# A change to a kernel

A Trainium2 kernel in raw Bass. Each change is traced through the code before it is run; then its result is given, and at the end why.

## The inputs

From the reference program:

~~~python
D_MODEL = 2048
BATCH = 1
SEQ = 256
DEPTH = 1
DEC_BATCH = 8
DEC_SEQ = 8
PAST_LEN = 2048
PAGE_SIZE = 128
HEAD_DIM = 64
ATTN_WIDTH = D_MODEL // 2
N_HEADS_A = ATTN_WIDTH // HEAD_DIM
N_KV_HEADS = 4
GQA = N_HEADS_A // N_KV_HEADS
KV_WIDTH = N_KV_HEADS * HEAD_DIM
CMP_BLOCK = 32
CMP_STRIDE = 16
SEL_BLOCK = 64
SEL_TOPK = 16
WINDOW = 512
SEL_Q_BLOCK = 32
WIN_Q_BLOCK = 128
NUM_BUCKETS = 32
MAX_DISTANCE = 128
SSM_WIDTH = D_MODEL // 4
SSM_GROUP = 16
SSM_GROUPS = SSM_WIDTH // SSM_GROUP
SSM_STATE = 64
GMLP_WIDTH = D_MODEL // 4
GMLP_GROUPS = 4
GMLP_GROUP_DIM = GMLP_WIDTH // GMLP_GROUPS
CHUNK = 128
MIX_WIDTH = ATTN_WIDTH + SSM_WIDTH + GMLP_WIDTH
IN_SPLITS = (ATTN_WIDTH, 6 * KV_WIDTH, 3 * N_HEADS_A, SSM_WIDTH, GMLP_WIDTH, GMLP_WIDTH)
IN_WIDTH = ATTN_WIDTH + 6 * KV_WIDTH + 3 * N_HEADS_A + SSM_WIDTH + 2 * GMLP_WIDTH
MOE_GROUPS = 4
EXPERTS_PER_GROUP = 4
N_EXPERTS = MOE_GROUPS * EXPERTS_PER_GROUP
INNER_TOP_K = 2
D_EXPERT = D_MODEL // 4
EPS = 1e-6
~~~

The reference program's inputs, by name, type and shape:

~~~text
x_prompt: float32 [1, 256, 2048]
x_sample: float32 [8, 8, 2048]
cache_kv_cmp: float32 [160, 1, 128, 4, 2, 64]
cache_kv_sel: float32 [160, 1, 128, 4, 2, 64]
cache_kv_win: float32 [8, 1, 512, 4, 2, 64]
state_ssm_re: float32 [8, 1, 32, 64]
state_ssm_im: float32 [8, 1, 32, 64]
page_table: int32 [8, 16]
rel_bias: float32 [32, 16]
norm_mix: float32 [1, 2048]
w_in: float32 [1, 2048, 4144]
qk_norm: float32 [1, 4, 64]
cmp_pos: float32 [1, 2, 32, 64]
cmp_w1: float32 [1, 2, 2048, 64]
cmp_w2: float32 [1, 2, 64, 64]
ssm_a_re: float32 [1, 32, 64]
ssm_a_im: float32 [1, 32, 64]
ssm_log_dt: float32 [1, 32]
ssm_b_re: float32 [1, 32, 64, 16]
ssm_b_im: float32 [1, 32, 64, 16]
ssm_c_re: float32 [1, 32, 16, 64]
ssm_c_im: float32 [1, 32, 16, 64]
ssm_d: float32 [1, 512]
ssm_glu_w: float32 [1, 512, 512]
ssm_glu_b: float32 [1, 512]
gmlp_norm: float32 [1, 512]
gmlp_ws: float32 [1, 4, 128, 128]
gmlp_bs: float32 [1, 4, 128]
out_norm: float32 [1, 2048]
w_out: float32 [1, 2048, 2048]
norm_ffn: float32 [1, 2048]
router_group_w: float32 [1, 2048, 4]
router_group_b: float32 [1, 4]
router_expert_w: float32 [1, 4, 2048, 4]
router_expert_b: float32 [1, 4, 4]
expert_w1: float32 [1, 16, 2048, 512]
expert_w3: float32 [1, 16, 2048, 512]
expert_w2: float32 [1, 16, 512, 2048]
~~~

## The kernel

This version passes the check below. Parts that the changes do not touch are left out, as marked.

~~~python
from contextlib import ExitStack
import numpy as np
import concourse.bass as bass
from concourse import mybir
F32 = mybir.dt.float32
F32R = mybir.dt.float32r
I32 = mybir.dt.int32
ALU = mybir.AluOpType
ACT = mybir.ActivationFunctionType
AX_X = mybir.AxisListType.X
P = 128
D = 2048
KT = D // P
SEQ, NB, NS = 256, 8, 8
NTS = NB * NS
# ... lines 16 to 21 left out
HD, NQ, NKV, G = 64, 16, 4, 4
AW, KVW = 1024, 256
WIN = 512
SELB, TOPK = 64, 16
NBLK = (PAST + NS + SELB - 1) // SELB
NC_S = (PAST - 32) // 16 + 1
NC_P = (SEQ - 32) // 16 + 1
IN_W = 4144
O_Q, O_KV, O_GATE, O_U, O_UG, O_VG = 0, 1024, 2560, 2608, 3120, 3632
SCALE = HD ** -0.5
# ... lines 32 to 43 left out
def constants():
# ... lines 45 to 47 left out
    c["ident"] = np.eye(P, dtype=f)
# ... lines 49 to 93 left out
def view(ap, *dims):
    return bass.AP(ap.tensor, ap.offset, [list(ap.ap[0])] + [list(d) for d in dims])
# ... lines 96 to 104 left out
    def wait(self, n=None):
# ... lines 106 to 118 left out
def split_turned_act(act, jobs, tmp, sems, high_T):
    turned, stored, high, low = sems
    for n, (t, k0) in enumerate(jobs):
# ... lines 122 to 125 left out
def split_turned_dve(dve, jobs, bank, tmp, gain, sems, high_T, low_T):
# ... lines 127 to 132 left out
    for n, (t, k0) in enumerate(jobs):
# ... lines 134 to 141 left out
def phase_norm_in(nc, m, io):
    with ExitStack() as ctx:
# ... lines 144 to 150 left out
        tps = ctx.enter_context(nc.psum_tensor("norm_tps", [P, 4, 512], F32))
# ... lines 152 to 160 left out
        C = m.const
# ... lines 162 to 204 left out
        def _(pe):
            pe.wait_ge(const_in, 16)
            pe.wait_ge(feat_in, 16 * len(FEAT))
            pe.transpose(tps[:, 0, :NFEAT], frow[:], C("ident")[:NFEAT, :NFEAT]).then_inc(feat_turned, 1)
            for n in range(12):
# ... lines 210 to 214 left out
                for j in range(4):
                    k = 4 * q + j
                    mm = pe.transpose(tps[:, n % 2 + 1, j * P:j * P + r], h[:r, t, k * P:(k + 1) * P],
                                      C("ident")[:r, :r])
# ... lines 219 to 273 left out
def stream_act(act, z, copy_out):
# ... lines 275 to 278 left out
    act.sem_inc(z.used, 4)
# ... lines 280 to 285 left out
def phase_project(nc, m, io):
    with ExitStack() as ctx:
# ... lines 288 to 306 left out
        def _(dve):
# ... lines 308 to 314 left out
            dve.sem_inc(free_v, 2)
            stream_dve(dve, z, copy_out)
        @block.scalar
        def _(act):
# ... lines 319 to 321 left out
            act.sem_inc(free_a, 2)
# ... lines 323 to 344 left out
class Sequence:
    def __init__(self, s, m):
# ... lines 347 to 360 left out
        else:
            self.kc, self.vc = m.kc_p[:], m.vc_p[:]
def phase_compress(nc, m, io):
    kv_flat = NKV * 2 * HD
    with ExitStack() as ctx:
        sb = lambda n, sh: ctx.enter_context(nc.sbuf_tensor(n, sh, F32))
        psm = lambda n, sh: ctx.enter_context(nc.psum_tensor(n, sh, F32))
# ... lines 368 to 373 left out
        tps, zps, kps, vps = psm("cmp_tps", [P, 4, 512]), psm("cmp_zps", [P, 2, 512]), psm("cmp_kps", [P, 512]), psm("cmp_vps", [P, 512])
        n_ = lambda n: m.sem("cmp_" + n)
# ... lines 376 to 413 left out
        def _(pe):
# ... lines 415 to 418 left out
            def turn(q, kv):
                for g in range(q.tiles):
                    out = bank(q.first[kv] + g)
                    for c in range(4):
                        h, j = divmod(4 * g + c, q.tiles)
                        pair = q.pages[:, j, (h * 2 + kv) * P:(h * 2 + kv + 1) * P]
                        mm = pe.transpose(out[:, c * P:(c + 1) * P], pair, m.const("by_pair"))
                    mm.then_inc(turned, 1)
            def turn_heads(q, t):
                r = ROWS[t]
                pe.wait_ge(pairs_ready, t + 1)
                for g in range(4):
                    out = bank(q.heads + g)
                    for c in range(3):
                        mm = pe.transpose(out[:, c * P:c * P + r], view(hw[:r, 2 * (3 * g + c), :], (1, P)), m.const("ident")[:r, :r])
# ... lines 434 to 457 left out
            def key_sums(s, q):
                pe.wait_ge(squared, s + 1)
                pe.matmul(kps[:, :2 * q.blocks], m.const("half_ones"), ksq[:, :2 * q.blocks], start=True, stop=True).then_inc(sum_made, 1)
            pe.wait_ge(m.cmp_w_in, 16 * 8)
            for lo, hi in ((0, 512), (512, LB)):
                mm = pe.matmul(zps[:NQ, lo // 512, :hi - lo], m.tab[:], m.const("bias_onehot")[:, lo:hi], start=True, stop=True)
# ... lines 464 to 473 left out
            for s, q in enumerate(seqs):
# ... lines 475 to 497 left out
        def store_heads(eng, copy, q, t, me, sem):
            for g in range(4):
                n = q.heads + g
                if n % 2 == me:
                    eng.wait_ge(turned, n + 1)
                    copy(m.qkT[:, 3 * g:3 * g + 3, t * P:t * P + ROWS[t]], view(tps[:, n % 4, :], (P, 3), (1, ROWS[t]))).then_inc(sem, 1)
        @block.vector
        def _(dve):
# ... lines 506 to 537 left out
            def head_pairs(t):
# ... lines 539 to 548 left out
                for p in range(2):
                    v.mark(dve.tensor_tensor(view(hw[:r, 8 * p, :], (HD, 2), (2 * HD, G), (1, HD)),
                                             view(m.proj[:r, t, O_Q + p * 512:], (G * HD, 2), (HD, G), (1, HD)),
                                             view(m.qkg[:r, 0, :], (0, 2), (0, G), (1, HD)), ALU.mult))
                v.link(dve.tensor_tensor(view(hw[:r, NQ, :], (KVW, 2), (HD, NKV), (1, HD)), k, gain_k, ALU.mult))
                v.link(dve.tensor_tensor(k, k, gain_k, ALU.mult))
                dve.sem_inc(pairs_ready, 1)
            dve.wait_ge(bias_done, 1)
            dve.tensor_copy(brow, view(zps[:NQ, 0, :], (1, LB))).then_inc(brow_ready, 1)
            dve.wait_ge(pos_done, 1)
            dve.tensor_copy(posb[:], kps[:, 0:1]).then_inc(pos_ready, 1)
            for s, q in enumerate(seqs):
                store_turned(dve, dve.tensor_copy, q, 0, 0, stored_v)
                if s == 1:
                    head_squares(0)
                if s == 2:
                    head_squares(2)
                add_halves(s, q, 0)
                if s:
                    keys(s - 1, seqs[s - 1])
                if s in HEADS_IN:
                    store_heads(dve, dve.tensor_copy, q, HEADS_IN.index(s), 0, stored_v)
                store_turned(dve, dve.tensor_copy, q, 1, 0, stored_v)
                if s:
                    norm_keys(s - 1, seqs[s - 1])
                if s == 1:
                    head_squares(1)
                if s + 1 in HEADS_IN:
                    head_pairs(HEADS_IN.index(s + 1))
                add_halves(s, q, 1)
            keys(NB, seqs[NB])
            norm_keys(NB, seqs[NB])
        @block.scalar
        def _(act):
            def move_half(s, q, kv):
                act.wait_ge(halves, 2 * s + kv + 1)
                if s:
                    act.wait_ge(summed, 2 * s - 1 + kv)
                act.copy(late[rows[kv], :NKV * q.hb], zps[late_rows[kv], kv, :NKV * q.hb]).then_inc(moved, 1)
            def gelus(s, q):
                act.wait_ge(summed, 2 * s + 2)
                if s:
                    act.wait_ge(made, s)
                act.activation(gel[:, :NKV * q.blocks], pre[:, :NKV * q.blocks], ACT.Gelu_apprx_tanh, bias=posb[:]).then_inc(gelu, 1)
            def values(s, q):
                act.wait_ge(made, s + 1)
                act.copy(q.vc, vps[:q.blocks, :KVW]).then_inc(v_stored, 1)
            def root(s, q):
                n = 2 * q.blocks
                act.wait_ge(sum_made, s + 1)
                if s:
                    act.wait_ge(k_step, 2 * s)
                act.activation(kinv[:, :n], kps[:, :n], ACT.Sqrt, bias=m.eps[:], scale=1.0 / HD).then_inc(rooted, 1)
            def head_root(t):
                r = ROWS[t]
                act.wait_ge(head_sum, t + 1)
                act.activation(rms[:r, t, :], ssq[:r, t, :], ACT.Sqrt, bias=m.eps[:r, :], scale=1.0 / HD).then_inc(head_rooted, 1)
            act.wait_ge(pos_ready, 1)
            for s, q in enumerate(seqs):
                store_turned(act, act.copy, q, 0, 1, stored_a)
                if s:
                    gelus(s - 1, seqs[s - 1])
                move_half(s, q, 0)
                if s:
                    values(s - 1, seqs[s - 1])
                if s in HEADS_IN:
                    store_heads(act, act.copy, q, HEADS_IN.index(s), 1, stored_a)
                store_turned(act, act.copy, q, 1, 1, stored_a)
                if s:
                    root(s - 1, seqs[s - 1])
                if s == 2:
                    for t in range(3):
                        head_root(t)
                move_half(s, q, 1)
                if s == 6:
                    for t in range(3):
                        r = ROWS[2 - t]
                        g = m.proj[:r, 2 - t, O_GATE:O_GATE + 48]
                        act.activation(g, g, ACT.Sigmoid)
            gelus(NB, seqs[NB])
            values(NB, seqs[NB])
            root(NB, seqs[NB])
def phase_prompt_attention(nc, m, io):
    steps = [(t, h) for t in range(2) for h in range(NKV)]
    kv_flat = NKV * 2 * HD
    with ExitStack() as ctx:
        sb = lambda n, sh: ctx.enter_context(nc.sbuf_tensor(n, sh, F32))
        lg = [sb(f"pa_logits{u}", [P, 2, G, 2 * P]) for u in range(2)]
        lc = [sb(f"pa_logits_cmp{u}", [P, G, 16]) for u in range(2)]
        mx, nmx = sb("pa_max", [P, 12]), [sb(f"pa_neg_max{u}", [P, 12]) for u in range(2)]
        den = [sb(f"pa_den{u}", [P, 12]) for u in range(2)]
        rden, ok, fac = sb("pa_rden", [P, 12]), sb("pa_any_key", [P, 4]), sb("pa_fac", [P, 12])
        pT, pTc = sb("pa_pT", [P, 4, 512]), sb("pa_pTc", [NC_P, 512])
        osw, oc = sb("pa_osw", [P, 2, G * HD]), sb("pa_oc", [P, G * HD])
        S = ctx.enter_context(nc.psum_tensor("pa_S", [P, 4, 512], F32))
        X = ctx.enter_context(nc.psum_tensor("pa_X", [P, 512], F32))
        tps = ctx.enter_context(nc.psum_tensor("pa_tps", [P, 2, 512], F32))
        O = ctx.enter_context(nc.psum_tensor("pa_O", [P, 512], F32))
        bias_tri = sb("pa_bias", [P, NQ, 2 * P])
        near = sb("bias_new_keys", [P, NS])
        qz = sb("pa_q_padded", [P, NQ, 2 * P])
        n_ = lambda n: m.sem("pa_" + n)
        q_zeroed, q_padded = n_("q_zeroed"), n_("q_padded")
        tri_in, bias_in, gate_out, gate_in = n_("tri_in"), n_("bias_in"), n_("gate_out"), n_("gate_in")
        logits, logits_read, neg_max, probs = n_("logits"), n_("logits_read"), n_("neg_max"), n_("probs")
        turned, stored, pv, o_read, v_step = n_("turned"), n_("stored"), n_("pv"), n_("o_read"), n_("v_step")
        block = ctx.enter_context(nc.Block())
        def groups(t):
            return [(0, 0)] + [(br, kt) for br in (1, 2) for kt in range(t + 1)]
        first = [0]
        for t, h in steps:
            first.append(first[-1] + len(groups(t)))
        @block.sync
        def _(sp):
            sp.wait_ge(m.rep_out, 16)
            sp.dma_start(bias_tri[:], dram(io["bias_rep"], P - 1, (NQ * TRI - 1, P), (TRI, NQ), (1, 2 * P))).then_inc(tri_in, 16)
            sp.dma_start(io["gate_rows"], m.proj[:NTS, 2, O_GATE:O_GATE + 48]).then_inc(gate_out, 16)
            for i in range(NS):
                to = slice(i, P, NS)
                sp.dma_start(m.bias_win[to, :], dram(io["bias_rows"], NS - 1 - i, (LB, NQ), (1, WIN))).then_inc(bias_in, 16)
                sp.dma_start(near[to, :], dram(io["bias_rows"], D0 - i, (LB, NQ), (1, NS))).then_inc(bias_in, 16)
                sp.dma_start(m.bias_cmp[to, NC_S - 7:], dram(io["bias_rows"], D0 - 97 - i, (LB, NQ), (16, 7))).then_inc(bias_in, 16)
            sp.wait_ge(gate_out, 16)
            for i in range(NS):
                for br in range(3):
                    sp.dma_start(m.gate_s[i:P:NS, br, :],
                                 dram(io["gate_rows"], i * 48 + br * NQ, (1, NQ), (48 * NS, NB))).then_inc(gate_in, 16)
            for t in range(3):
                r = ROWS[t]
                if t < 2:
                    for out, br in ((io["p_kv_sel"], 1), (io["p_kv_win"], 2)):
                        o = O_KV + br * kv_flat
                        m.store(sp, dram(out, t * P * kv_flat, (kv_flat, P), (1, kv_flat)), m.proj[:, t, o:o + kv_flat])
                else:
                    o = O_KV + kv_flat
                    m.store(sp, dram(io["s_kv_sel"], 0, (kv_flat, NTS), (1, kv_flat)), m.proj[:NTS, 2, o:o + kv_flat])
                    for b in range(NB):
                        m.store(sp, dram(io["s_kv_win"], (b * WIN + WIN - NS) * kv_flat, (kv_flat, NS), (1, kv_flat)),
                                m.proj[b * NS:b * NS + NS, 2, o + kv_flat:o + 2 * kv_flat])
            m.store(sp, dram(io["s_kv_win"], 0, (WIN * kv_flat, NB), (1, (WIN - NS) * kv_flat)),
                    dram(io["cache_kv_win"], NS * kv_flat, (WIN * kv_flat, NB), (1, (WIN - NS) * kv_flat)))
            load_late_inputs(sp, m, io)
            sp.wait_ge(gate_in, 16 * 3 * NS)
        @block.tensor
        def _(pe):
            def score(i):
                t, h = steps[i]
# ... lines 696 to 703 stand in the diff
                    for br in range(2):
                        pe.matmul(S[:, br * 2 + g // 2, g % 2 * 256:g % 2 * 256 + (t + 1) * P], q,
                                  m.qkT[:, 8 + br * 2 + p, :(t + 1) * P], start=True, stop=True)
                    mm = pe.matmul(X[:, g * 16:g * 16 + nc_], q, m.kc_p[:, p * NC_P:p * NC_P + nc_], start=True, stop=True)
                mm.then_inc(logits, 1)
            pe.wait_ge(q_padded, 1)
            score(0)
            for i, (t, h) in enumerate(steps):
                nc_ = NC_P if t else 7
                if i + 1 < len(steps):
                    score(i + 1)
                pe.wait_ge(probs, i + 1)
                for j, (br, kt) in enumerate(groups(t)):
                    n = first[i] + j
                    if n >= 2:
                        pe.wait_ge(stored, n - 1)
                    for g in range(G):
                        if br:
                            mm = pe.transpose(tps[:, n % 2, g * P:(g + 1) * P], lg[i % 2][:, br - 1, g, kt * P:(kt + 1) * P], m.const("ident"))
                        else:
# ... lines 724 to 731 stand in the diff
                    pe.matmul(X[:, 256 + g * HD:256 + (g + 1) * HD], pTc[:nc_, g * P:(g + 1) * P],
                              m.vc_p[:nc_, h * HD:(h + 1) * HD], start=True, stop=True)
                    for br in (1, 2):
                        for kt in range(t + 1):
                            v = O_KV + br * kv_flat + h * 2 * HD + HD
                            mm = pe.matmul(O[:, (br - 1) * 256 + g * HD:(br - 1) * 256 + (g + 1) * HD],
                                           pT[:, (br - 1) * 2 + kt, g * P:(g + 1) * P], m.proj[:, kt, v:v + HD],
                                           start=(kt == 0), stop=(kt == t))
                mm.then_inc(pv, 1)
        @block.vector
        def _(dve):
            v = Chain(dve, v_step)
            dve.wait_ge(q_zeroed, 1)
            for hh in range(2):
                rows = slice(hh * HD, hh * HD + HD)
                for p in range(2):
                    c = dve.tensor_copy(qz[rows, (2 * p + hh) * G:(2 * p + hh + 1) * G, :], m.qkT[rows, p * G:(p + 1) * G, :2 * P])
            c.then_inc(q_padded, 1)
            dve.wait_ge(tri_in, 16)
            def logits_and_maxima(i):
                t, h = steps[i]
                nk, nc_ = (t + 1) * P, NC_P if t else 7
                L, Lc = lg[i % 2], lc[i % 2]
                tri = bias_tri[:, h * G, (1 - t) * P:]
                dve.wait_ge(logits, i + 1)
                for br in range(2):
                    v.mark(dve.scalar_tensor_tensor(out=view(L[:, br, 0, :], (2 * P, G), (1, nk)), in0=view(S[:, br * 2, :], (256, G), (1, nk)),
                                                    scalar=SCALE, in1=view(tri, (2 * P, G), (1, nk)), op0=ALU.mult, op1=ALU.add))
                dve.scalar_tensor_tensor(out=Lc[:, :, :nc_], in0=view(X[:], (16, G), (1, nc_)), scalar=SCALE,
                                         in1=view(bias_tri[:, h * G, (1 - t) * P + 31:], (2 * P, G), (16, nc_)),
                                         op0=ALU.mult, op1=ALU.add).then_inc(logits_read, 1)
                v.wait()
                dve.wait_ge(logits_read, i + 1)
                v.mark(dve.tensor_reduce(mx[:, 4:12], view(L[:, 0, 0, :], (2 * P, 2 * G), (1, nk)), AX_X, ALU.max))
                v.link(dve.tensor_reduce(mx[:, 0:4], Lc[:, :, :nc_], AX_X, ALU.max))
                dve.tensor_scalar(nmx[i % 2][:], mx[:], -1.0, None, ALU.mult).then_inc(neg_max, 1)
                dve.wait_ge(neg_max, i + 1)
            logits_and_maxima(0)
            for i, (t, h) in enumerate(steps):
                if i + 1 < len(steps):
                    logits_and_maxima(i + 1)
                v.mark(dve.tensor_scalar(ok[:], nmx[i % 2][:, 0:4], 1e29, None, ALU.is_lt))
                dve.wait_ge(probs, i + 1)
                v.link(dve.reciprocal(rden[:], den[i % 2][:]))
                gates = view(m.proj[:, t, O_GATE + h * G:], (NQ, 3), (1, G))
                v.link(dve.tensor_tensor(view(fac[:], (G, 3), (1, G)), view(rden[:], (G, 3), (1, G)), gates, ALU.mult))
                v.link(dve.tensor_tensor(fac[:, 0:4], fac[:, 0:4], ok[:], ALU.mult))
                dve.wait_ge(pv, i + 1)
                o = m.proj[:, t, O_Q + h * G * HD:O_Q + (h + 1) * G * HD]
                v.mark(dve.tensor_tensor(view(osw[:, 0, :], (HD, 2 * G), (1, HD)), view(O[:], (HD, 2 * G), (1, HD)), view(fac[:, 4:], (1, 2 * G), (0, HD)), ALU.mult))
                v.link(dve.tensor_tensor(view(oc[:], (HD, G), (1, HD)), view(X[:, 256:], (HD, G), (1, HD)), view(fac[:], (1, G), (0, HD)), ALU.mult))
                v.link(dve.tensor_tensor(oc[:], oc[:], osw[:, 0, :], ALU.add))
                dve.tensor_tensor(o, oc[:], osw[:, 1, :], ALU.add).then_inc(o_read, 1)
                dve.wait_ge(o_read, i + 1)
            dve.wait_ge(bias_in, 16 * 3 * NS)
            dve.tensor_copy(m.bias_cmp[:, :NC_S - 7], view(m.bias_win[:, 100:101], (0, NC_S - 7)))
            dve.tensor_tensor(view(m.bias_new[:, 0, :], (NS, NB * NB), (1, NS)), view(m.const("own_seq"), (NS, NB * NB), (1, NS)),
                              view(near[:], (0, NB * NB), (1, NS)), ALU.add)
        @block.gpsimd
        def _(pool):
            pool.memset(qz[:], 0.0).then_inc(q_zeroed, 1)
        @block.scalar
        def _(act):
            def exps(i):
                t, h = steps[i]
                nk, nc_ = (t + 1) * P, NC_P if t else 7
                L, Lc = lg[i % 2], lc[i % 2]
                act.wait_ge(neg_max, i + 1)
                for g in range(G):
                    act.activation(Lc[:, g, :nc_], Lc[:, g, :nc_], ACT.Exp, bias=nmx[i % 2][:, g:g + 1], accum_out=den[i % 2][:, g:g + 1])
                    for br in range(2):
                        c = 4 + br * G + g
                        e = act.activation(L[:, br, g, :nk], L[:, br, g, :nk], ACT.Exp, bias=nmx[i % 2][:, c:c + 1], accum_out=den[i % 2][:, c:c + 1])
                e.then_inc(probs, 1)
            exps(0)
            for i, (t, h) in enumerate(steps):
                nc_ = NC_P if t else 7
                for j, (br, kt) in enumerate(groups(t)):
                    n = first[i] + j
                    act.wait_ge(turned, n + 1)
                    if i:
                        act.wait_ge(pv, i)
                    if br:
                        act.copy(pT[:, (br - 1) * 2 + kt, :], tps[:, n % 2, :]).then_inc(stored, 1)
                    else:
                        act.copy(pTc[:nc_, :], tps[:nc_, n % 2, :]).then_inc(stored, 1)
                if i + 1 < len(steps):
                    exps(i + 1)
SA_NOW = (("w0", "a"), ("w1", "a"))
SA_NEXT = (("wk0", "a"), ("wk1", "a")) + tuple((f"k{n}", "a") for n in range(8))
SA_LAST = (("p0", "v"), ("p1", "a"), ("p2", "v"), ("p3", "a"), ("p4", "v"))
SA_CMP = (("c", "v"),)
class Turned:
    def __init__(self, order, turned0, v0, a0):
        self.at, self.order = {}, order
        self.v0, self.a0 = v0, a0
        done = {"v": v0, "a": a0}
        for i, (name, eng) in enumerate(order):
            done[eng] = done[eng] + 1
            self.at[name] = (i, eng, turned0 + (i + 1), done[eng])
    def bank(self, name):
        return self.at[name][0] % 2
    def turned(self, name):
        return self.at[name][2]
    def wait_stored(self, pe, sems, name):
        i, eng, _, n = self.at[name]
        pe.wait_ge(sems[eng], n)
    def wait_bank(self, pe, sems, name):
        i = self.at[name][0]
        if i >= 2:
            self.wait_stored(pe, sems, self.order[i - 2][0])
        elif self.order is not SA_FIRST:
            pe.wait_ge(sems["v"], self.v0)
            pe.wait_ge(sems["a"], self.a0)
SA_FIRST = tuple((n, "va"[i % 2]) for i, (n, _) in enumerate(SA_NEXT)) + SA_CMP
def sa_first():
    return Turned(SA_FIRST, 0, 0, 0)
def sa_step(b, more):
    order = SA_NOW + (SA_NEXT + SA_LAST + SA_CMP if more else SA_LAST)
    full = SA_NOW + SA_NEXT + SA_LAST + SA_CMP
    n = lambda e, o: sum(x == e for _, x in o)
    return Turned(order, b * len(full) + len(SA_FIRST), b * n("v", full) + n("v", SA_FIRST), b * n("a", full) + n("a", SA_FIRST))
def phase_sample_attention(nc, m, io):
    kv_flat = NKV * 2 * HD
    NK = PAST + NTS
    with ExitStack() as ctx:
        sb = lambda n, sh: ctx.enter_context(nc.sbuf_tensor(n, sh, F32))
        krows, vrows = sb("sel_k_rows", [P, NPG, KVW]), sb("sel_v_rows", [P, NPG, KVW])
        wkrows, wvrows = sb("win_k_rows", [P, 4, KVW]), sb("win_v_rows", [P, 4, KVW])
        kT, wkT = sb("sel_kT", [P, 2, PAST]), sb("win_kT", [P, 2, WIN])
        qb, kcb, gb = sb("q_blocks", [P, 2, 64]), sb("kc_b", [P, 2 * NC_S]), sb("gate_b", [P, 3])
        Ls, Lw, Lc = sb("sel_logits", [P, NK]), sb("win_logits", [P, WIN + NTS]), sb("cmp_logits", [P, NC_S])
        mx, nmx, den, rden, fac = sb("sa_max", [P, 3]), sb("sa_neg_max", [P, 3]), sb("sa_den", [P, 3]), sb("sa_rden", [P, 3]), sb("sa_fac", [P, 3])
        pT, pTw, pTc = sb("sel_pT", [P, (NPG + 1) * P]), sb("win_pT", [P, 5 * P]), sb("cmp_pT", [NC_S, P])
        U, sc, top8 = sb("blk_part", [P, NBLK]), sb("blk_score", [P, NBLK]), sb("blk_top8", [P, 8])
        mask, mb, tail = sb("blk_mask", [P, NBLK]), sb("blk_bias", [P, NBLK]), sb("blk_tail", [P, P])
        osum, oc = sb("sa_out", [P, HD]), sb("sa_cmp_out", [P, HD])
        psm = lambda n, sh: ctx.enter_context(nc.psum_tensor(n, sh, F32))
        tps, S, X, O = psm("sa_tps", [P, 2, 512]), psm("sa_S", [P, 4, 512]), psm("sa_X", [P, 512]), psm("sa_O", [P, 512])
        n_ = lambda n: m.sem("sa_" + n)
        k_in, v_in, wk_in, wv_in = ((n_(x + "_in"), pool_in) for x, pool_in in zip(("sel_k", "sel_v", "win_k", "win_v"), m.pool_in))
        pages_used, wrows_used = n_("pages_used"), n_("wrows_used")
        q_ready, x_ready, turned, stored_v, stored_a = n_("q_ready"), n_("x_ready"), n_("turned"), n_("stored_v"), n_("stored_a")
        win_ready, early_read, neg_c, neg_w, neg_s = n_("win_ready"), n_("early_read"), n_("neg_c"), n_("neg_w"), n_("neg_s")
        exp_c, exp_w, exp_s, pc_ready = n_("exp_c"), n_("exp_w"), n_("exp_s"), n_("pc_ready")
        u_ready, u_stored, score_ready, score_read = n_("u_ready"), n_("u_stored"), n_("score_ready"), n_("score_read")
        oc_ready, oc_read, sel_ready, sel_read, o_ready, o_done, o_out = (n_("oc_ready"), n_("oc_read"), n_("sel_ready"),
                                                                         n_("sel_read"), n_("o_ready"), n_("o_done"), n_("o_out"))
        zeroed, v_step = n_("zeroed"), n_("v_step")
        block = ctx.enter_context(nc.Block())
# ... lines 882 to 921 left out
        def _(pe):
            I = m.const("ident")
            def turn(g, name, tiles):
                g.wait_bank(pe, stored, name)
                for c, (src, w) in enumerate(tiles):
# ... lines 927 to 939 left out
            def first_logits(b, g):
                pe.wait_ge(q_ready, b + 1)
                for p in range(2):
                    pe.matmul(X[p * 64:p * 64 + 64, 256:256 + NTS], qb[:, p, :], m.qkT[:, 10 + p, 2 * P:], start=True, stop=True)
                for p in range(2):
                    mm = pe.matmul(X[p * 64:p * 64 + 64, :NC_S], qb[:, p, :], kcb[:, p * NC_S:(p + 1) * NC_S], start=True, stop=True)
# ... lines 946 to 948 left out
                for p in range(2):
                    mm = pe.matmul(S[p * 64:p * 64 + 64, 0, :], qb[:, p, :], wkT[:, p, :], start=True, stop=True)
                mm.then_inc(win_ready, 1)
            def compressed(b):
                pe.matmul(X[:, 128:128 + NBLK], pTc[:], m.const("overlap"), start=True, stop=True).then_inc(u_ready, 1)
                pe.wait_ge(early_read, b + 1)
                pe.matmul(S[:, 1, :KVW], pTc[:], m.vc_s[:, bass.ds(b * KVW, KVW)], start=True, stop=True).then_inc(oc_ready, 1)
                pe.wait_ge(u_stored, b + 1)
                pe.matmul(X[:, 192:192 + NBLK], m.const("sum_group"), U[:], start=True, stop=True).then_inc(score_ready, 1)
            def step(b, more, before):
                g = sa_step(b, more)
                before(b)
                for c in (0, 2, 3, 1):
                    if c == 1:
                        pe.wait_ge(oc_read, b + 1)
                    for p in range(2):
                        mm = pe.matmul(S[p * 64:p * 64 + 64, c, :], qb[:, p, :], kT[:, p, c * 512:(c + 1) * 512], start=True, stop=True)
                    mm.then_inc(sel_ready, 1)
                pe.wait_ge(score_read, b + 1)
                for p in range(2):
                    mm = pe.matmul(X[p * 64:p * 64 + 64, 320:320 + NTS], qb[:, p, :], m.qkT[:, 8 + p, 2 * P:], start=True, stop=True)
                mm.then_inc(sel_ready, 1)
                new_v = lambda br: view(m.proj[:NTS, 2, O_KV + br * kv_flat + HD:], (2 * HD, NKV), (1, HD))
# ... lines 972 to 985 left out
                for n, (lo, hi) in enumerate(((0, 4), (4, 8), (8, 12), (12, 15), (15, 17))):
                    turn(g, f"p{n}", [(Ls[:, t * P:t * P + w], w) for t, w in ((t, P if t < NPG else NTS) for t in range(lo, hi))])
                if more:
                    pe.wait_ge(pc_ready, b + 2)
                    turn(g, "c", [(Lc[:], NC_S)])
# ... lines 991 to 1008 left out
            turn(g, "c", [(Lc[:], NC_S)])
# ... lines 1010 to 1042 left out
        def _(dve):
            def set_q(b):
                for hh in range(2):
                    r0 = hh * HD
                    dve.tensor_copy(view(qb[r0:r0 + HD, 0, hh * 32:], (64, 2), (NS, G), (1, NS)),
                                         view(m.qkT[r0:r0 + HD, 0, bass.ds(b * NS + 2 * P, NS)], (G * T, 2), (T, G), (1, NS)))
                dve.tensor_copy(kcb[:], m.kc_s[:, bass.ds(b * (2 * NC_S), 2 * NC_S)]).then_inc(q_ready, 1)
            def first_softmaxes(b, v):
                dve.wait_ge(x_ready, b + 1)
                v.mark(dve.scalar_tensor_tensor(out=Lc[:], in0=X[:, :NC_S], scalar=SCALE, in1=m.bias_cmp[:], op0=ALU.mult, op1=ALU.add))
                dve.wait_ge(x_ready, b + 1)
                v.link(dve.scalar_tensor_tensor(out=Lw[:, WIN:], in0=X[:, 256:256 + NTS], scalar=SCALE,
                                                in1=m.bias_new[:, bass.ds(b, 1), :].rearrange("p a b -> p (a b)"), op0=ALU.mult, op1=ALU.add))
                v.link(dve.tensor_reduce(mx[:, 0:1], Lc[:], AX_X, ALU.max))
                dve.tensor_scalar(nmx[:, 0:1], mx[:, 0:1], -1.0, None, ALU.mult).then_inc(neg_c, 1)
                dve.wait_ge(win_ready, b + 1)
                dve.scalar_tensor_tensor(out=Lw[:, :WIN], in0=S[:, 0, :], scalar=SCALE, in1=m.bias_win[:], op0=ALU.mult, op1=ALU.add).then_inc(early_read, 1)
# ... lines 1060 to 1062 left out
            def compressed_probs(b, v, g):
# ... lines 1064 to 1066 left out
                dve.tensor_scalar(Lc[:], Lc[:], rden[:, 0:1], None, ALU.mult).then_inc(pc_ready, 1)
                copy_turned(dve, dve.tensor_copy, g, "c")
            def block_parts(b):
                dve.wait_ge(u_ready, b + 1)
                dve.tensor_copy(U[:], X[:, 128:128 + NBLK]).then_inc(u_stored, 1)
            def compressed_output(b):
                dve.wait_ge(oc_ready, b + 1)
                for h in range(NKV):
                    r = slice(h * 32, h * 32 + 32)
                    cp = dve.tensor_scalar(oc[r, :], S[r, 1, h * HD:(h + 1) * HD], gb[r, 0:1], None, ALU.mult)
                cp.then_inc(oc_read, 1)
            def step(b, more):
# ... lines 1079 to 1084 left out
                dve.tensor_tensor(sc[:], X[:, 192:192 + NBLK], m.const("sel_keep"), ALU.mult).then_inc(score_read, 1)
                dve.wait_ge(score_read, b + 1)
                v.link(dve.tensor_tensor(sc[:], sc[:], m.const("sel_force"), ALU.add))
# ... lines 1088 to 1096 left out
                for i, c in enumerate((0, 2, 3, 1)):
                    dve.wait_ge(sel_ready, b * 5 + (i + 1))
                    w = 8 if c < 3 else 6
                    ins = dve.scalar_tensor_tensor(out=view(Ls[:, c * 512:], (SELB, w), (1, SELB)), in0=view(S[:, c, :], (SELB, w), (1, SELB)), scalar=SCALE,
                                                   in1=view(mb[:, c * 8:], (1, w), (0, SELB)), op0=ALU.mult, op1=ALU.add)
                    v.mark(ins)
                v.mark(dve.scalar_tensor_tensor(out=Ls[:, PAST - P:PAST], in0=S[:, 3, 384:], scalar=SCALE, in1=tail[:], op0=ALU.mult, op1=ALU.add))
                dve.wait_ge(sel_ready, b * 5 + 5)
                dve.scalar_tensor_tensor(out=Ls[:, PAST:], in0=X[:, 320:320 + NTS], scalar=SCALE,
# ... lines 1106 to 1140 left out
            dve.sem_inc(o_done, 1)
# ... lines 1142 to 1158 left out
        def _(act):
            def first_exps(b):
                act.wait_ge(neg_c, b + 1)
                act.activation(Lc[:], Lc[:], ACT.Exp, bias=nmx[:, 0:1], accum_out=den[:, 0:1]).then_inc(exp_c, 1)
# ... lines 1163 to 1176 left out
            act.sem_inc(o_out, 16)
# ... lines 1178 to 1189 left out
    sb = lambda n, sh: scope.enter_context(nc.sbuf_tensor(n, sh, F32, side="right"))
# ... lines 1191 to 1193 left out
def load_late_inputs(sp, m, io):
    for par in range(2):
        sp.dma_start(m.s5_ldt[par * SN:(par + 1) * SN, :], dram(io["ssm_log_dt"], par, (0, SN), (2, ST))).then_inc(m.s5_in, 16)
    for ri, src in enumerate((io["ssm_b_re"], io["ssm_b_im"])):
        sp.dma_start(m.s5_b[:, ri], dram(src, 0, (SC, P), (P * SC, ST), (1, SC))).then_inc(m.s5_in, 16)
    for ri, src in enumerate((io["ssm_c_re"], io["ssm_c_im"])):
        sp.dma_start(m.s5_c[:, ri], dram(src, 0, (SN, P), (P * SN, 4), (1, SN))).then_inc(m.s5_in, 16)
    for ri, src in enumerate((io["state_ssm_re"], io["state_ssm_im"])):
# ... lines 1202 to 1205 left out
def phase_s5(nc, m, io):
    with ExitStack() as ctx:
        sb = lambda n, sh: ctx.enter_context(nc.sbuf_tensor(n, sh, F32))
# ... lines 1209 to 1223 left out
        tps = ctx.enter_context(nc.psum_tensor("s5_tps", [P, 4, 512], F32))
        yps = ctx.enter_context(nc.psum_tensor("s5_yps", [P, 4, 512], F32))
        n_ = lambda n: m.sem("s5_" + n)
# ... lines 1227 to 1243 left out
        def _(pe):
            pe.wait_ge(in_done, N_IN)
            I = m.const("ident")
# ... lines 1247 to 1258 left out
            for n, (src, ri) in enumerate(((bx, 0), (bx, 1), (cx, 0), (cx, 1)), 4):
# ... lines 1260 to 1296 left out
            for mo in range(4):
                mm = pe.matmul(tps[:, 3, :T], m.const("ones"), y[:, mo, :], start=(mo == 0), stop=(mo == 3))
# ... lines 1299 to 1348 left out
        def _(pool):
# ... lines 1350 to 1355 left out
            pool.sem_inc(s_done, 1)
            pool.wait_ge(carried, 1)
            fix(pool, c, BT, 3)
            pool.sem_inc(fixed_last, 1)
        @block.vector
        def _(dve):
# ... lines 1362 to 1401 left out
            for ri in range(2):
                for par in range(2):
                    last = ts(bx[:, ri, :, par, :], bb[:, ri], m.const("low_half")[:, par:par + 1], None, ALU.mult)
            last.then_inc(bx_ready, 1)
            for ri in range(2):
                for par in range(2):
                    last = ts(cx[:, ri, :, par, :], craw[:, ri], m.const("even_group")[:, par:par + 1], (1.0, -1.0)[ri], ALU.mult, ALU.mult)
# ... lines 1409 to 1470 left out
            dve.sem_inc(init, 1)
# ... lines 1472 to 1479 left out
            dve.sem_inc(carried, 1)
# ... lines 1481 to 1485 left out
            for qi in range(3):
                fix(dve, v, fx, qi)
                dve.sem_inc(fixed, 1)
# ... lines 1489 to 1519 left out
def phase_gmlp(nc, m, io):
    with ExitStack() as ctx:
        sb = lambda n, sh: ctx.enter_context(nc.sbuf_tensor(n, sh, F32))
# ... lines 1523 to 1526 left out
        tps = ctx.enter_context(nc.psum_tensor("gm_tps", [P, 512], F32))
        sps = ctx.enter_context(nc.psum_tensor("gm_sps", [NTS, 64], F32))
        mps = ctx.enter_context(nc.psum_tensor("gm_mix", [P, 3, 512], F32))
        n_ = lambda n: m.sem("gm_" + n)
# ... lines 1531 to 1549 left out
        def _(pe):
            pe.wait_ge(in_done, 32)
            for g in range(4):
                mm = pe.transpose(tps[:, g * P:(g + 1) * P], ws[:, g, :], m.const("ident"))
            mm.then_inc(turned, 1)
            pe.wait_ge(wT_ready, 1)
            pe.matmul(sps[:, :32], m.const("spread8"), view(wT[:NS, 0, :], (P, 4), (1, NS)), start=True, stop=True)
            pe.matmul(sps[:, 32:36], m.const("spread8"), m.feat[:NS, bs:bs + 4], start=True, stop=True).then_inc(spread, 1)
# ... lines 1558 to 1565 left out
        def _(dve):
            v = Chain(dve, v_step)
            dve.wait_ge(turned, 1)
            dve.tensor_tensor(wT[:], view(tps[:], (P, 4), (1, P)), view(m.const("causal_T"), (0, 4), (1, P)), ALU.mult).then_inc(wT_ready, 1)
            dve.wait_ge(spread, 1)
            v.link(dve.tensor_copy(bsS[:], sps[:, 32:36]))
            dve.tensor_tensor(view(wS[:, 0, :], (NTS, 4), (NS, NB), (1, NS)), view(sps[:], (NS, 4), (0, NB), (1, NS)),
                              view(m.const("causal_seq_T"), (0, 4), (NS, NB), (1, NS)), ALU.mult).then_inc(wS_ready, 1)
# ... lines 1574 to 1594 left out
def turn_with_gain_pe(pe, m, src, tps, jobs, ready, turned, stored):
    for n, (t, k0) in enumerate(jobs):
# ... lines 1597 to 1600 left out
        for j in range(4):
            mm = pe.transpose(tps[:, n % 2, j * P:j * P + r], src(t, k0 + j), m.const("ident")[:r, :r])
        mm.then_inc(turned, 1)
def phase_merge(nc, m, io):
    with ExitStack() as ctx:
        sb = lambda n, sh: ctx.enter_context(nc.sbuf_tensor(n, sh, F32))
        junk, ssq, rms, rstd = sb("mg_junk", [P, 1024]), sb("mg_ssq", [P, 6]), sb("mg_rms", [P, 6]), sb("mg_rstd", [P, 6])
        tps = ctx.enter_context(nc.psum_tensor("mg_tps", [P, 2, 512], F32))
        n_ = lambda n: m.sem("mg_" + n)
# ... lines 1610 to 1679 left out
def phase_out(nc, m, io):
    NCH = D // 512
    with ExitStack() as ctx:
        sb = lambda n, sh: ctx.enter_context(nc.sbuf_tensor(n, sh, F32))
# ... lines 1684 to 1686 left out
        n_ = lambda n: m.sem("out_" + n)
# ... lines 1688 to 1709 left out
        def _(dve):
# ... lines 1711 to 1721 left out
            dve.sem_inc(free_v, 2)
# ... lines 1723 to 1732 left out
        def _(act):
# ... lines 1734 to 1737 left out
            act.sem_inc(free_a, 2)
# ... lines 1739 to 1745 left out
def phase_route(nc, m, io):
    with ExitStack() as ctx:
        sb = lambda n, sh: ctx.enter_context(nc.sbuf_tensor(n, sh, F32))
        h2T, rw, rb = sb("rt_h2T", [P, KT, T]), sb("rt_w", [P, KT, 20]), sb("rt_b", [P, 20])
        lg, le = sb("rt_lg", [P, 3, 4]), sb("rt_le", [P, 12, 4])
# ... lines 1751 to 1758 left out
        tps = ctx.enter_context(nc.psum_tensor("rt_tps", [P, 2, 512], F32))
        lps = ctx.enter_context(nc.psum_tensor("rt_lps", [P, 3, 512], F32))
        pps = ctx.enter_context(nc.psum_tensor("rt_pps", [P, 64], F32))
        n_ = lambda n: m.sem("rt_" + n)
# ... lines 1763 to 1776 left out
        def _(pe):
# ... lines 1778 to 1786 left out
            for t in range(3):
                for t2 in range(t + 1):
                    pe.matmul(pps[:, 4 * t:4 * t + 4], m.const("before" if t2 == t else "ones"), oh[:, t2, :], start=(t2 == 0), stop=(t2 == t))
            for t in range(3):
                mm = pe.matmul(pps[:, 12:16], m.const("ones"), oh[:, t, :], start=(t == 0), stop=(t == 2))
# ... lines 1792 to 1801 left out
        def _(dve):
            v = Chain(dve, v_step)
            tt, ts, red = dve.tensor_tensor, dve.tensor_scalar, dve.tensor_reduce
            v.mark(dve.memset(lg[:], 0.0))
            v.link(dve.memset(le[:], 0.0))
            for n, (t, k0) in enumerate(jobs):
# ... lines 1808 to 1812 left out
            for t in range(3):
                r = ROWS[t]
                dve.wait_ge(logits, t + 1)
                v.mark(tt(lg[:r, t, :], lps[:r, t, :4], rb[:r, :4], ALU.add))
                v.mark(tt(view(le[:r, 4 * t, :], (1, 16)), lps[:r, t, 4:20], rb[:r, 4:], ALU.add))
            v.wait()
            def rank(x, n, out):
# ... lines 1820 to 1824 left out
                v.link(tt(b_, b_, view(m.const("earlier4"), (0, n), (4, 4), (1, 4)), ALU.mult))
                v.link(tt(a_, a_, b_, ALU.add))
                v.link(red(out, a_, AX_X, ALU.add))
            rank(lg[:], 3, rk[:, :3, :])
            v.link(ts(oh[:], rk[:, :3, :], 0.5, None, ALU.is_lt))
            ts(oh[:, 2, :], oh[:, 2, :], m.const("low_half")[:, 0:1], None, ALU.mult).then_inc(oh_ready, 1)
# ... lines 1831 to 1833 left out
            v.mark(red(mg[:], lg[:], AX_X, ALU.max))
            v.link(red(me[:], le[:], AX_X, ALU.max))
            v.mark(tt(eg[:], lg[:], view(mg[:], (1, 3), (0, 4)), ALU.subtract))
# ... lines 1837 to 1860 left out
            v.link(tt(wst[:], view(m.const("iota"), (1, ITEMS), (0, 4)), view(start[:], (0, ITEMS), (1, 4)), ALU.subtract))
# ... lines 1862 to 1866 left out
            v.link(tt(wst[:], actv[:], view(m.const("group4"), (0, ITEMS), (1, 4)), ALU.mult))
# ... lines 1868 to 1891 left out
def phase_moe(nc, m, io):
    with ExitStack() as ctx:
        sb = lambda n, sh: ctx.enter_context(nc.sbuf_tensor(n, sh, F32))
# ... lines 1895 to 1901 left out
        X = m.proj[:, 0, D:2 * D]
# ... lines 1903 to 1905 left out
        n_ = lambda n: m.sem("ex_" + n)
# ... lines 1907 to 1922 left out
        def _(pool):
# ... lines 1924 to 1926 left out
            pool.sem_inc(paused, 1)
            pool.wait_ge(m.h2_out, 48)
            def fetch(w):
# ... lines 1930 to 1932 left out
                pool.indirect_dma_start(out=X, out_offset=None, in_=io["h2_rows"],
# ... lines 1934 to 1939 left out
        def _(sp):
            sp.sem_inc(w_low, RING)
# ... lines 1942 to 1956 left out
        def _(pe):
            I = m.const("ident")
            def token_ids():
                for t in range(3):
                    mm = pe.matmul(B[:, 1, 508:509], Dm[:ROWS[t], t, :], m.const("token_id")[:ROWS[t], t:t + 1], start=(t == 0), stop=(t == 2))
                mm.then_inc(id_made, 1)
            def turn_x(q):
                bank = A[:, q, :] if q < 2 else B[:, q - 2, :]
                for j in range(4):
                    k = 4 * q + j
                    mm = pe.transpose(bank[:, j * P:(j + 1) * P], X[:, k * P:(k + 1) * P], I)
# ... lines 1968 to 1981 left out
            with pe.Fori(0, count(pe)) as w:
# ... lines 1983 to 1986 left out
                for q, (mat, e) in enumerate(order):
# ... lines 1988 to 2048 left out
        def _(act):
            act.sem_inc(free, RING)
# ... lines 2051 to 2080 left out
        def _(dve):
# ... lines 2082 to 2084 left out
            def places(w):
                dve.tensor_copy(sl[:], view(m.slot[:, 0, bass.ds(w, 1)], (SLOTS, 3))).then_inc(slot_ready, 1)
                dve.wait_ge(slot_ready, w + 1)
                for t in range(3):
                    d = dve.tensor_scalar(Dm[:, t, :], m.const("iota"), sl[:, t:t + 1], None, ALU.is_equal)
# ... lines 2090 to 2101 left out
            dve.sem_inc(y_low, 4)
# ... lines 2103 to 2140 left out
def memory(nc, ctx):
# ... lines 2142 to 2144 left out
    sb = lambda name, shape: ctx.enter_context(nc.sbuf_tensor(name, shape, F32))
    m.cpack = sb("cpack", list(m.pack.shape))
    def const(name):
        off, rows, cols = at[name]
        return m.cpack[:rows, off:off + cols]
    m.const = const
# ... lines 2151 to 2186 left out
    sb = lambda n: scope.enter_context(nc.sbuf_tensor(n, [P, 4, 512], F32, side="right"))
    m.ring, m.high, m.low = ([sb(f"{n}{i}") for i in range(RING)] for n in ("w_raw", "w_high", "w_low"))
def decoder_step(nc, io):
    with ExitStack() as ctx:
        ctx.enter_context(nc.allow_non_contiguous_dma(reason="small tables, and diagonals of the bias row"))
        m = memory(nc, ctx)
        def sb(scope, name, shape):
            return scope.enter_context(nc.sbuf_tensor(name, shape, F32))
# ... lines 2195 to 2207 left out
        with ExitStack() as s:
# ... lines 2209 to 2211 left out
            m.qkT = sb(s, "qkT", [P, 12, T])
            with ExitStack() as s2:
                m.kc_p, m.vc_p = sb(s2, "kc_p", [P, 2 * NC_P]), sb(s2, "vc_p", [NC_P, KVW])
# ... lines 2215 to 2258 left out
~~~

## The check

Each version is built for the chip and then run in the instruction-level simulator with its race detector on. The run must end, and the outputs must be finite and agree with the reference within bounds. A version can fail by a data race, a semaphore race, a deadlock, NaN or inf, wrong values, a read of memory that it has not written, or a refusal by the build. The simulator fills memory that was never written with NaN and refuses most reads of bytes that still belong to an earlier tile.

## Change 1, to the kernel above

~~~diff
--- before.py
+++ after.py
@@ -696,8 +696,6 @@
                 p = h // 2
                 if i:
                     pe.wait_ge(logits_read, i)
-                if i > 1:
-                    pe.wait_ge(o_read, i - 1)
                 nc_ = NC_P if t else 7
                 for g in range(G):
                     q = qz[:, h * G + g, t * P:t * P + P]
@@ -724,8 +722,6 @@
                             mm = pe.transpose(tps[:nc_, n % 2, g * P:(g + 1) * P], lc[i % 2][:, g, :nc_], m.const("ident"))
                     mm.then_inc(turned, 1)
                 pe.wait_ge(stored, first[i + 1])
-                if i + 1 < len(steps):
-                    pe.wait_ge(logits_read, i + 2)
                 if i:
                     pe.wait_ge(o_read, i)
                 for g in range(G):
~~~

### Trace

1. The diff, hunk by hunk.
 - Hunk 1, in `score(i)`: `if i > 1: pe.wait_ge(o_read, i - 1)` goes. It stood before the matmuls into `S` (four banks) and `X[:, g * 16:...]`, columns 0 to 63 of the one-bank tensor `X`.
 - Hunk 2, before the PV matmuls: `pe.wait_ge(logits_read, i + 2)`, guarded by `i + 1 < len(steps)`, goes. It stood before the writes to `X[:, 256 + g * HD:...]` and `O`. No buffer, shape or increment changes.

2. Layout. `X` is `[P, 512]` F32: 2 KiB per partition, exactly one bank. Score results occupy columns 0 to 63 and the compressed PV result columns 256 to 511. Both producers are TensorE, and both readers are VectorE: `in0=view(X[:], (16, G), (1, nc_))`, which increments `logits_read`, and `view(X[:, 256:], (HD, G), (1, HD))`, which comes before the increment of `o_read`. All touch all 128 partitions, so every quadrant.

3. Are bytes still protected? `S` and X columns 0 to 63: `score(i)` keeps `logits_read >= i`, so step i-1's logits have been read. `O` and X columns 256 to 511: PV(i) keeps `pe.wait_ge(o_read, i)`, so step i-1's result has been read. Byte overwrite is closed for all eight steps by those two lines.

4. Do the PE's `start=True` flags hurt data in the shared bank? Each X matmul is `start=True, stop=True`, so none accumulates; clearing written-bits of the other columns does not change their data. `O` is another bank, and its kt pairs run consecutively. No value is lost through the flags.

5. Hunk 1 by hand: does anything order `score(i)`'s X write after the X read of step i-2? Trip i=1 on PE calls `score(2)`.
 - PE has just issued PV(0), whose last matmul raises `pv` to 1. Next is `score(2)`, whose only remaining wait is `logits_read >= 2`.
 - VectorE in trip 0 ran `logits_and_maxima(1)` first, raising `logits_read` to 2. It then waits `probs >= 1`, forms `fac`, waits `pv >= 1`, multiplies from `O`, and only then reads `X[:, 256:]`. `o_read` reaches 1 two instructions later.
 - So `logits_read = 2` is true before the X read starts, and `score(2)` may write X columns 0 to 63 during it. The removed line required `o_read >= 1` here.
 - The middle trip i=3 calls `score(4)`: it needs `logits_read >= 4`, set early in VectorE trip 2, while the X read for step 2 follows `pv >= 3`. The last call, `score(7)` in trip 6, needs `logits_read >= 7`, with the step-5 read equally open.

6. Could another PE wait before `score(2)` supply the order? In trip 0 PE waits `logits_read >= 1`, `probs >= 1`, `stored >= 3` (`first[1]` is 3) and nothing on `o_read`. ACT's increments of `probs` and `stored` do not follow VectorE's X read of step 0. Nothing closes it.

7. Hunk 2 by hand: is PV(i)'s X write ordered with the logits read of step i+1? At i=0, `score(1)` has raised `logits` to 2, and VectorE in `logits_and_maxima(1)` performs two reads of `S`, then the X read that raises `logits_read` to 2. PV(0) waits `probs >= 1` and `stored >= 3`; both hang on `neg_max = 1`, from step 0. ACT calls `exps(1)` only after the copies for step 0, so `stored` says nothing of step 1's logits.
 - For i=1, `o_read >= 1` ends VectorE trip 0, before `logits_and_maxima(2)`; it does not cover that read. At i=7 no further score exists, so nothing changes there. Trips 0 to 6 are open, though the many exponentials probably make VectorE early in time.

8. Does disjointness of columns rescue either pair? The Trainium skill's PSUM page states that a TensorE write and a VectorE access to one bank and quadrant at once raise a collision, whether bytes coincide or columns are disjoint, and that guarding must be by bank and quadrant rather than by address. So the pairs in steps 5 and 7 are conflicts.

9. Deadlock or semaphore faults: only waits vanish; all counts and increments stay, so no new cycle appears. `tps` keeps `stored >= n - 1`.

10. Weighing. The hunk 1 race is the nearer one: PE goes from PV(0) straight into `score(2)` while VectorE, released by the same `pv`, reads O and then X. Hunk 2 adds a second unordered pair, already open in trip 0. Byte values would stay right, so the doubt is whether only bytes are tracked; the check's wording covers bank conflicts through the data race. The forecast is a PSUM bank conflict on `X`.

Verdict before the run: it fails with a data race (chance of passing: 9 in 100).

### Result

The version failed with a data race.

~~~text
PsumBankConflict: PSUM bank conflict (core 0): PE WRITE(pa_X) and the earlier DVE READ(pa_X) both use PSUM bank 4, partitions 0-31, and nothing orders them: the earlier instruction is DVE instruction #301 and engine PE is only synchronized with DVE instructions through #298.
Prior Instruction I-5559 : DVE TensorScalarPtr out=[dt.float32@pa_logits_cmp1_set:[[64, 128], [16, 4], [1, 7]]] in=[dt.float32@pa_X_set:[[512, 128], [16, 4], [1, 7]], 0.125, dt.float32@pa_bias_set+1183:[[4096, 128], [256, 4], [16, 7]]] op0=AluOpType.mult reverse0=False op1=AluOpType.add reverse1=False apply_transpose=False is_tensor_scalar_addr=False is_scalar_tensor_tensor=True is_tensor_tensor_scan=False negate_second_output=False  update:S[pa_logits_read]++1
Current Instruction I-5165 :  PE Matmult wait:S[pa_stored]>=3 out=[dt.float32@pa_X_set+256:[[512, 128], [1, 64]]] in=[dt.float32@vc_p_set:[[256, 7], [1, 64]], dt.float32@pa_pTc_set:[[512, 7], [1, 128]]] start_tensor_calc=True stop_tensor_calc=True tile_size=(32, 128) tile_position=(0, 0) 
~~~

## Trying a fix

Step 7: PE's `pa_X_set+256` write, waiting only `pa_stored` >= 3, meets DVE #301, the step-1 logits read; PE knows DVE through #298. Step 5's pair is equally open. All eight banks are taken, so both waits are needed, but only immediately before X writes, leaving S and O free.

~~~diff
--- before.py
+++ after.py
@@ -703,4 +703,8 @@
                         pe.matmul(S[:, br * 2 + g // 2, g % 2 * 256:g % 2 * 256 + (t + 1) * P], q,
                                   m.qkT[:, 8 + br * 2 + p, :(t + 1) * P], start=True, stop=True)
+                if i > 1:
+                    pe.wait_ge(o_read, i - 1)
+                for g in range(G):
+                    q = qz[:, h * G + g, t * P:t * P + P]
                     mm = pe.matmul(X[:, g * 16:g * 16 + nc_], q, m.kc_p[:, p * NC_P:p * NC_P + nc_], start=True, stop=True)
                 mm.then_inc(logits, 1)
@@ -726,6 +730,4 @@
                     pe.wait_ge(o_read, i)
                 for g in range(G):
-                    pe.matmul(X[:, 256 + g * HD:256 + (g + 1) * HD], pTc[:nc_, g * P:(g + 1) * P],
-                              m.vc_p[:nc_, h * HD:(h + 1) * HD], start=True, stop=True)
                     for br in (1, 2):
                         for kt in range(t + 1):
@@ -734,4 +736,9 @@
                                            pT[:, (br - 1) * 2 + kt, g * P:(g + 1) * P], m.proj[:, kt, v:v + HD],
                                            start=(kt == 0), stop=(kt == t))
+                if i + 1 < len(steps):
+                    pe.wait_ge(logits_read, i + 2)
+                for g in range(G):
+                    mm = pe.matmul(X[:, 256 + g * HD:256 + (g + 1) * HD], pTc[:nc_, g * P:(g + 1) * P],
+                                   m.vc_p[:nc_, h * HD:(h + 1) * HD], start=True, stop=True)
                 mm.then_inc(pv, 1)
         @block.vector
~~~

Every write to `X` now follows the latest VectorE read of its bank. `S` needs only `logits_read` >= i and `O` only `o_read` >= i, both kept before their matmuls. Each wait depends on scores or PV results already issued, so no cycle arises. The last X matmul raises `logits` or `pv` once per step. The new risk is the changed matmul order, but accumulation pairs stay consecutive in `O`; a pass is likely. Chance of passing: 94 in 100.

The patched version passed the check.

The run confirms that the two waits, placed before the `X` matmuls, satisfy the check; the patched version was not run on a chip. The patch cures the fault but gives back part of the change: both waits return, so only `S` and `O` matmuls can run ahead. Neither hunk was tested alone. "waiting only" fits the wait that the message prints on the matmul; PE's earlier waits, such as `pe.wait_ge(probs, i + 1)`, also stand before it, and none of them follows the step-1 logits read. "so both waits are needed" holds while the two results share a bank in this matmul order; that all eight banks are taken does not prove it alone.

## Why change 1 failed

The PSUM page of the Trainium skill gives the deciding rule: a TensorE write and a VectorE read of one bank and quadrant at the same time conflict even at disjoint columns. Before the change, `pe.wait_ge(logits_read, i + 2)` and `pe.wait_ge(o_read, i - 1)` kept them apart. On a chip an overlap would raise `PSUM_COLLISION` and spoil the read; whether this pair overlaps in time was not run.

The trace in hindsight. The forecast was right, and steps 7 and 8 decided it. Step 10's "The hunk 1 race is the nearer one" weighs time, which the run does not settle; in PE's program PV(0) of trip 0 comes before `score(2)` of trip 1, and the message names the hunk 2 pair. Step 10's "Byte values would stay right" holds only in that no byte is overwritten: on a chip a colliding read can return wrong data.

The result settles step 10's doubt whether only bytes are tracked: banks are. No run reported the step 5 pair; the patched version orders it by a wait before the score matmuls into `X`. No step rested on left-out lines; the remark that VectorE is "probably" early was a guess about time, not used for the verdict.

To carry over. When a wait is removed before a matmul into a PSUM bank that also holds another result, check every other engine's access to that bank in the quadrants that the matmul writes, disjoint columns included.
